# A change to a kernel

A Trainium2 kernel in Tile. Each change is traced through the code before it is run; then its result is given, and at the end why.

## The inputs

From the reference program:

~~~python
D_MODEL = 1024
BATCH = 1
SEQ = 512
DEPTH = 1
D_FF = 2816
RMS_EPS = 1e-6
N_DIR = 2
D_HYENA = 512
HYENA_ORDER = 2
HYENA_BANDS = 16
HYENA_EMB = 2 * HYENA_BANDS + 1
HYENA_FFN = 64
HYENA_MIN_DECAY = abs(math.log(1e-2)) / 1.5
HYENA_MAX_DECAY = abs(math.log(1e-2)) / 0.3
FILTER_EPS = 1e-6
D_RWKV = 512
RWKV_HEAD = 64
RWKV_HEADS = D_RWKV // RWKV_HEAD
DECAY_LORA = 64
AAA_LORA = 64
GATE_LORA = 160
GN_EPS = 64e-5
N_HY_IN = 3 * D_HYENA
N_RW_IN = 3 * D_RWKV + N_DIR * (DECAY_LORA + AAA_LORA) + GATE_LORA
N_GATE = 2 * D_MODEL
N_IN = N_HY_IN + N_RW_IN + N_GATE
DEPTH_2 = 2
N_A = DEPTH_2 // 2
N_B = DEPTH_2 - N_A
A_HEADS = 8
A_QK_DIM = D_MODEL // 2 // A_HEADS
A_V_DIM = D_MODEL // A_HEADS
A_QK_W = A_HEADS * A_QK_DIM
A_V_W = A_HEADS * A_V_DIM
A_IN_WIDTH = 2 * A_QK_W + A_V_W + 2 * A_HEADS + A_V_W
A_CHUNK = 128
B_HEADS = 8
B_Q_LORA = 384
B_KV_LORA = 256
B_NOPE = 128
B_ROPE = 64
B_V = 128
B_QBLOCK = 128
ROPE_THETA = 10000.0
D_FF_2 = 4 * D_MODEL
EPS = 1e-6
def setup_inputs(seed=0):
    out = dict(first_inputs(seed))
    for name, value in second_inputs(seed + 1).items():
        if name != "x":
            out[name + "_2"] = value
    return out
def setup_inputs(seed=0):
    import zlib
    import numpy as np
    out = dict(_drawn_inputs(seed))
    spreads = {}
    factors = {'rw_w2': 3.657,
     'rw_k_k': 5.124,
     'rw_k_a': 3.487,
     'rw_ln_w': 4.85,
     'rw_ln_b': 8.0,
     'ffn2_norm': 3.066,
     'norm_g_2': 3.071,
     'a_head_g_2': 8.0,
     'kv_ada_b_2': 3.66,
     'kv_norm_g_2': 8.0,
     'kv_latent_g_2': 8.0,
     'b_q_latent_g_2': 8.0}
    for name, (base, spread) in spreads.items():
        noise = np.random.default_rng([zlib.crc32(name.encode()), seed]).standard_normal(out[name].shape)
        drawn = base * np.exp(spread * noise) if base else spread * noise
        out[name] = __import__('jax').numpy.asarray(drawn.astype(out[name].dtype))
    for name, factor in factors.items():
        out[name] = (out[name] * factor).astype(out[name].dtype)
    return out
~~~

## The kernel

This version passes the check below. Parts that the changes do not touch are left out, as marked.

~~~python
import itertools
import math
from contextlib import ExitStack
import numpy as np
import concourse.bacc as bacc
import concourse.bass as bass
import concourse.tile as tile
from concourse import mybir
from concourse.bass_utils import run_bass_kernel_spmd
F32 = mybir.dt.float32
F32R = mybir.dt.float32r
I32 = mybir.dt.int32
AF = mybir.ActivationFunctionType
ALU = mybir.AluOpType
AX = mybir.AxisListType
PSUM = bass.MemoryType.PSUM
DRAM = bass.MemoryType.DRAM
EXP_HALF = math.exp(-0.5)
TWO_PI = 2.0 * math.pi
EVEN_ODD = np.concatenate([np.arange(0, 512, 2), np.arange(1, 512, 2)])
HALVES = (slice(0, 256), slice(256, 512))
_VECS = [
# ... lines 23 to 27 left out
_COL = {}
# ... lines 29 to 32 left out
N_COLS = _n
_CST = [
# ... lines 35 to 37 left out
_CS = {}
# ... lines 39 to 42 left out
N_CST = _n
N_EARLY = _CS["inv"]
def _columns(v):
    v = np.asarray(v).reshape(-1)
    pad = -len(v) % 128
    if pad:
        v = np.concatenate([v, np.zeros(pad, v.dtype)])
    return v.reshape(-1, 128).T
def _pad_cols(w, n):
    return np.concatenate([w, np.zeros(w.shape[:-1] + (n - w.shape[-1],), w.dtype)], axis=-1)
def _blocks(w):
    k, m = w.shape
    return np.ascontiguousarray(w.reshape(k // 128, 128, m // 128, 128).transpose(2, 1, 0, 3))
def _flat(w):
    b = _blocks(w)
    return np.ascontiguousarray(b.transpose(1, 0, 2, 3).reshape(128, -1, 128))
def _wide(w):
    k, m = w.shape
    return np.ascontiguousarray(w.reshape(k // 256, 2, 128, m // 512, 512).transpose(3, 0, 2, 1, 4))
def _constants():
    c = np.zeros((128, N_CST), np.float64)
    def put(name, v):
        v = np.asarray(v)
        c[: v.shape[0], _CS[name]: _CS[name] + v.shape[1]] = v
    i = np.arange(128)
    put("ident", np.eye(128))
    put("blk", (i[:, None] // 64 == i[None] // 64))
    same = i[:, None] // 64 == i[None] // 64
    put("tri", np.concatenate([
        same & (i[:, None] <= i[None]), same & (i[:, None] >= i[None])], 1))
    s, t = i[:, None] % 64, np.arange(64)[None]
    sign = np.where(i[:, None] < 64, -1.0, 1.0)
    put("mab", np.concatenate([sign * (s < t), sign * (s > t)], 1))
    put("mrb", np.concatenate([s <= t, s >= t], 1))
    put("i64", s == t)
    put("negt", -(EVEN_ODD / 511.0).reshape(4, 128).T)
    put("inv", np.tile((10000.0 ** (-np.arange(32) / 32.0))[:, None], (4, 1)))
    put("sgn", np.where(i // 32 % 2 == 0, -1.0, 1.0)[:, None])
    put("cmask", i[:, None] <= i[None])
    put("cneg", np.where(i[None] <= i[:, None], 0.0, -1e30))
    f, n = np.arange(256)[None], EVEN_ODD[:, None]
    half = TWO_PI * (f + 0.5) * (n + 0.5) / 1024.0
# ... lines 85 to 94 left out
def _arrays(p):
# ... lines 96 to 134 left out
    a["b_out"] = _blocks(f["b_w_out_2"][0])
    a["mlp1"] = np.stack([_blocks(w) for w in f["mlp_w1_2"]])
    a["mlp2"] = np.stack([_blocks(w) for w in f["mlp_w2_2"]])
    a["ada"] = np.concatenate([
# ... lines 139 to 151 left out
class _Pool:
    def __init__(s, K, name, side):
        s.K = K
        s.cm = K.tc.tile_pool(name=name, bufs=1, side=side, reuse_waits="tile")
        s.pool = s.cm.__enter__()
    def t(s, tag, bufs=1, dt=F32, shape=(128, 512)):
        s.K.n += 1
        return s.pool.tile(list(shape), dt, name=f"{tag}{s.K.n}", tag=tag, bufs=bufs)
    def pair(s, tag, bufs=1):
        t = s.t(tag, bufs, F32R, (128, 2, 512))
        return t[:, 0, :], t[:, 1, :]
    def load(s, tag, bufs, src, rows=128):
        t = s.t(tag, bufs)
        s.K.nc.sync.dma_start(t[0:rows, :], src)
        return t
    def close(s):
        s.cm.__exit__(None, None, None)
def _run(steps):
    for _ in steps:
        pass
def _step(side, n):
    for _ in range(n):
        next(side, None)
class _Kernel:
    NRAW, NW, NHOLD, NMM, NSM = 3, 3, 5, 4, 4
    def __init__(s, tc, nc, a, ctx):
        s.tc, s.nc, s.a, s.n = tc, nc, a, 0
        s.cp = ctx.enter_context(tc.tile_pool(name="const", bufs=1))
        s.pp = ctx.enter_context(tc.tile_pool(name="ps", bufs=1, space=PSUM))
        s.dp = ctx.enter_context(tc.tile_pool(name="dr", bufs=1, space=DRAM))
# ... lines 182 to 190 left out
    def mm(s):
        s.n += 1
        return s.pp.tile([128, 512], F32, name=f"mm{s.n}", tag="mm", bufs=s.NMM)
    def sm(s):
        s.n += 1
        return s.pp.tile([128, 512], F32, name=f"sm{s.n}", tag="sm", bufs=s.NSM)
    def const(s, shape, dt=F32):
        s.n += 1
        return s.cp.tile(list(shape), dt, name=f"c{s.n}")
    def dram(s, shape, dt=F32):
        s.n += 1
        return s.dp.tile(list(shape), dt, name=f"d{s.n}")
    def pool(s, name, side="left"):
        return _Pool(s, name, side)
    def col(s, name, k=0):
        o = _COL[name] + k
        return s.cols[:, o:o + 1]
    def cs(s, name, lo=0, hi=None):
        w, o, c = dict(_CST)[name], _CS[name], s.cst
        if o >= N_EARLY:
            o, c = o - N_EARLY, s.cst2
        return c[:, o + lo:o + (w if hi is None else hi)]
    def late(s, X):
        s.cst2 = X.t("cst2", shape=(128, N_CST - N_EARLY))
        s.nc.scalar.dma_start(s.cst2[:, :], s.a["cst"][:, N_EARLY:])
    def wload(s, ap, hold=False):
        nc = s.nc
        k = ap.shape[1]
        raw = s.wp.t("wr", s.NRAW, F32, (128, 8, 128))
        hi, lo = [(s.hp if hold else s.wp).t(n, s.NHOLD if hold else s.NW, F32R, (128, 8, 128)) for n in ("wh", "wl")]
        nc.sync.dma_start(raw[:, 0:k, :], ap)
        nc.scalar.copy(hi[:, 0:k, :], raw[:, 0:k, :])
        nc.vector.tensor_tensor(lo[:, 0:k, :], raw[:, 0:k, :], hi[:, 0:k, :].bitcast(F32), ALU.subtract)
        return hi, lo
    def split(s, src, pair, scale=None):
        nc = s.nc
        hi, lo = pair
        if scale is None:
            nc.scalar.copy(hi, src)
            nc.vector.tensor_tensor(lo, src, hi.bitcast(F32), ALU.subtract)
        else:
            nc.scalar.activation(hi, src, AF.Copy, scale=scale)
            nc.vector.scalar_tensor_tensor(lo, src, scale, hi.bitcast(F32), ALU.mult, ALU.subtract)
        return pair
    def mac(s, ps, w, x, start, stop):
        nc = s.nc
        (whi, wlo), (xhi, xlo) = w, x
        nc.tensor.matmul(ps, whi, xhi, start=start, stop=False)
        nc.tensor.matmul(ps, whi, xlo, start=False, stop=False)
        nc.tensor.matmul(ps, wlo, xhi, start=False, stop=stop)
    def linear(s, ps, ap, xs):
        n = ap.shape[1]
        parts = -(-n // 8)
        step = -(-n // parts)
        ws = [s.wload(ap[:, i:min(i + step, n)]) for i in range(0, n, step)]
        for k in range(n):
            hi, lo = ws[k // step]
            s.mac(ps, (hi[:, k % step, :], lo[:, k % step, :]), xs[k], k == 0, k == n - 1)
    def columns(s, blocks, xs, put):
        for m, ap in enumerate(blocks):
            ps = s.mm()
            s.linear(ps[:, :], ap, xs)
            put(m, slice(0, 512), ps[:, :])
    def weights(s):
        s.n += 1
        s.gp = s.pool(f"xg{s.n}", "right")
        s.xg, s.rg = [s.gp.pair("xg", 8) for _ in range(8)], s.gp.t("rg")
        s.wp = s.pool(f"w{s.n}", "right")
    def unweights(s):
        s.wp.close()
        s.gp.close()
    def hold(s, side="right"):
        s.n += 1
        s.hp = s.pool(f"hold{s.n}", side)
    def unhold(s):
        s.hp.close()
    def project(s, blocks, xs, put, then):
        ws = []
        for ts in HALVES:
            for m, ap in enumerate(blocks):
                if len(ws) == m:
                    ws.append(s.wload(ap, m < s.NHOLD))
                ps, (hi, lo) = s.mm(), ws[m]
                for k in range(len(xs)):
                    s.mac(ps[:, ts], (hi[:, k, :], lo[:, k, :]), [z[:, ts] for z in xs[k]], k == 0, k == len(xs) - 1)
                put(m, ts, ps[:, ts])
            then(ts)
    def lead(s, blocks, xs, hold=True, between=None):
        ws = [s.wload(ap, hold) for ap in blocks]
        ps = [s.mm() if hold and i < s.NMM else s.sm() for i in range(len(blocks))]
        for ts in HALVES:
            for k in range(len(xs)):
                for (hi, lo), p in zip(ws, ps):
                    s.mac(p[:, ts], (hi[:, k, :], lo[:, k, :]), [z[:, ts] for z in xs[k]], k == 0, k == len(xs) - 1)
            if between and ts == HALVES[0]:
                between()
        return ps
    def flat(s, ap):
        n, w = ap.shape[1], None
        for i in range(n):
            if i % 8 == 0:
                w = s.wload(ap[:, i:min(i + 8, n)])
            yield w[0][:, i % 8, :], w[1][:, i % 8, :]
    def wide(s, ap, xs):
        nc = s.nc
        kc = ap.shape[1]
        for n in range(ap.shape[0]):
            ps = [s.mm() for _ in range(4)]
            for i in range(kc):
                whi, wlo = [w.rearrange("p a b -> p (a b)").rearrange("p (k m) -> p k m", k=2) for w in s.wload(
                    ap[n, i].rearrange("p k (a b) -> p (k a) b", a=4))]
                for j in range(2):
                    k = 2 * i + j
                    for t in range(4):
                        ts = slice(128 * t, 128 * t + 128)
                        s.mac(ps[t][:, :], (xs[k][0][:, ts], xs[k][1][:, ts]), (whi[:, j, :], wlo[:, j, :]),
                              k == 0, k == 2 * kc - 1)
            for t in range(4):
                yield n, t, ps[t]
    def rstd(s, P, acc, n, eps=0, ones=None, tag="rs"):
        nc = s.nc
        ps = s.sm()
        nc.tensor.matmul(ps[:, :], s.ones[:, :] if ones is None else ones, acc[:, :], start=True, stop=True)
        r = P.t(tag)
        nc.scalar.activation(r[:, :], ps[:, :], AF.Sqrt, scale=1.0 / n, bias=s.eps[:, eps:eps + 1])
        nc.vector.reciprocal(r[:, :], r[:, :])
        return r
    def sumsq(s, P, acc, src, tag="sq"):
        nc = s.nc
        sq = P.t(tag, 2)
        nc.scalar.activation(sq[:, :], src, AF.Square)
        if acc is not None:
            nc.gpsimd.tensor_tensor(sq[:, :], acc[:, :], sq[:, :], ALU.add)
        return sq
    def squares(s, P, xs, ts, n, out):
        nc, acc = s.nc, [None, None]
        for k, x in enumerate(xs):
            q, eng = k % 2, (nc.vector, nc.gpsimd)[k % 2]
            sq = P.t("sa" if acc[q] is None else "sq", 4, shape=(128, 256))
# ... lines 330 to 335 left out
        ps = s.sm()
        acc = [t for t in acc if t is not None]
        for i, t in enumerate(acc):
            nc.tensor.matmul(ps[:, 0:256], s.ones[:, :], t[:, :], start=i == 0, stop=i == len(acc) - 1)
        nc.scalar.activation(out, ps[:, 0:256], AF.Sqrt, scale=1.0 / n, bias=s.eps[:, 0:1])
        nc.vector.reciprocal(out, out)
    def prep(s, P, x, gname):
        def half(ts):
            for k in range(8):
                s.split(x[k][:, ts], [z[:, ts] for z in s.xg[k]], s.col(gname, k))
            _run(s.squares(P, x, ts, 1024, s.rg[:, ts]))
        return half
    def normed(s, P, x, gname):
        nc, rs = s.nc, s.rg
        def half(ts):
            _run(s.squares(P, x, ts, 1024, rs[:, ts]))
            for k in range(8):
                t = P.t("g2", 3, shape=(128, 256))
                nc.vector.scalar_tensor_tensor(t[:, :], x[k][:, ts], s.col(gname, k), rs[:, ts], ALU.mult, ALU.mult)
                s.split(t[:, :], [z[:, ts] for z in s.xg[k]])
        return half
    def shifted(s, P, x, rs, mods, ts):
        nc = s.nc
        for k in range(8):
            t = P.t("g2", 3, shape=(128, 256))
            sc, sh = mods[0][:, k:k + 1], mods[1][:, k:k + 1]
            hi, lo = [z[:, ts] for z in s.xg[k]]
            nc.vector.scalar_tensor_tensor(t[:, :], x[k][:, ts], sc, rs[:, ts], ALU.mult, ALU.mult)
            nc.scalar.activation(hi, t[:, :], AF.Identity, bias=sh)
            nc.vector.scalar_tensor_tensor(lo, t[:, :], sh, hi.bitcast(F32), ALU.add, ALU.subtract)
    def modulated(s, P, x, mods):
        rs = P.t("rs", 2)
        def half(ts):
            _run(s.squares(P, x, ts, 1024, rs[:, ts]))
            s.shifted(P, x, rs, mods, ts)
        return rs, half
    def residual(s, P, x, y, gcol, ts):
        nc = s.nc
        rs = P.t("rs", 2)
        _run(s.squares(P, y, ts, 1024, rs[:, ts]))
        for k in range(8):
            t = P.t("g2", 3, shape=(128, 256))
            nc.vector.scalar_tensor_tensor(t[:, :], y[k][:, ts], gcol[:, k:k + 1], rs[:, ts], ALU.mult, ALU.mult)
            (nc.vector, nc.gpsimd)[k % 3 == 0].tensor_tensor(x[k][:, ts], x[k][:, ts], t[:, :], ALU.add)
    def mlp(s, X, x, l, gcol, follow, beside=None):
        nc, a = s.nc, s.a
        hs = s.xg
        first = s.lead([a["mlp1"][l, f] for f in range(5)], hs)
        s.unhold()
        P = s.pool(f"mlp{l}")
        y = [P.t("y", 8) for _ in range(8)]
        side = iter(beside() if beside else ())
        for q in range(4):
            h = []
            for f in range(8 * q, 8 * q + 8):
                if f < len(first):
                    ps = first[f]
                else:
                    ps = s.sm() if f == len(first) else s.mm()
                    s.linear(ps[:, :], a["mlp1"][l, f], hs)
                t = P.t("r", 3)
                nc.scalar.activation(t[:, :], ps[:, :], AF.Relu)
                nc.gpsimd.tensor_tensor(t[:, :], t[:, :], t[:, :], ALU.mult)
                h.append(s.split(t[:, :], P.pair("h", 8)))
                _step(side, 2 if f > 7 else 0)
            def put(m, ts, ps):
                if q == 0:
                    nc.scalar.copy(y[m][:, ts], ps)
                else:
                    nc.vector.tensor_tensor(y[m][:, ts], y[m][:, ts], ps, ALU.add)
                _step(side, 2)
            w = [a["mlp2"][l, m, :, 8 * q:8 * q + 8] for m in range(8)]
            if q < 3:
                s.columns(w, h, put)
            else:
                for _ in side:
                    pass
                s.hold()
                out, after = follow()
                def then(ts):
                    s.residual(X, x, y, gcol, ts)
                    after(ts)
                s.project(w, h, put, then)
        P.close()
        return out
    def ffn(s, X, x, wgu, wdn, follow, beside=None, rate=2, first=None, groups=(8, 7, 7)):
        nc, xg, rs = s.nc, s.xg, s.rg
        f0, first = 0, first or s.lead([wgu[f, j] for f in range(2) for j in range(2)], xg)
        s.unhold()
        P = s.pool("ffn")
        side = iter(beside() if beside else ())
        for n in groups:
            h = []
            for f in range(f0, f0 + n):
                if 2 * f < len(first):
                    pg, pu = first[2 * f:2 * f + 2]
                else:
                    pg, pu = [s.sm() if 2 * f == len(first) else s.mm() for _ in range(2)]
                    s.linear(pg[:, :], wgu[f, 0], xg)
                    s.linear(pu[:, :], wgu[f, 1], xg)
                t1, t2 = P.t("g", 2), P.t("up", 2)
                nc.vector.tensor_tensor(t1[:, :], pg[:, :], rs[:, :], ALU.mult)
                nc.scalar.activation(t1[:, :], t1[:, :], AF.Silu)
                nc.vector.tensor_tensor(t2[:, :], pu[:, :], rs[:, :], ALU.mult)
                nc.gpsimd.tensor_tensor(t1[:, :], t1[:, :], t2[:, :], ALU.mult)
                h.append(s.split(t1[:, :], P.pair("h", max(groups))))
                _step(side, rate if f > 5 else 0)
            def put(m, ts, ps):
                nc.vector.scalar_tensor_tensor(x[m][:, ts], ps, 0.5, x[m][:, ts], ALU.mult, ALU.add)
                _step(side, rate)
            w = [wdn[m, :, f0:f0 + n] for m in range(8)]
            f0 += n
            if f0 < 22:
                s.columns(w, h, put)
            else:
                for _ in side:
                    pass
                s.hold()
                out, after = follow()
                s.project(w, h, put, after)
        P.close()
        return out
def _reduce(K, ang, n):
    nc = K.nc
    big = 12582912.0
    nc.vector.tensor_scalar(n, ang, 1.0 / TWO_PI, big, ALU.mult, ALU.add)
    nc.vector.tensor_scalar(n, n, big, None, ALU.subtract)
    c1 = 6.28125
    c2 = float((np.array([TWO_PI - c1], np.float32).view(np.uint32) & np.uint32(0xFFFFF000)).view(np.float32)[0])
    c3 = float(np.float32(TWO_PI - c1 - c2))
    for c in (c1, c2, c3):
        nc.vector.scalar_tensor_tensor(ang, n, -c, ang, ALU.mult, ALU.add)
def _sin(K, ang):
    lim = 3.1415925
    K.nc.vector.tensor_scalar(ang, ang, lim, -lim, ALU.min, ALU.max)
    K.nc.scalar.activation(ang, ang, AF.Sin)
def _dft(K, P, j, shape, width=1536):
    raw = P.t("kt", shape=(128, width))[:, 0:1024]
    K.nc.sync.dma_start(raw, K.a["dft"][j])
    pair = [P.t(f"dft{j}", 2, F32R, (128, 1024)) for _ in range(2)]
    K.split(raw, [t[:, :] for t in pair])
    return [t.rearrange("p (k n) -> p k n", k=shape) for t in pair]
def _filters(K, kd):
    nc, a = K.nc, K.a
    P = K.pool("filters", "right")
# ... lines 481 to 485 left out
    ps = K.sm()
# ... lines 487 to 492 left out
    ps = K.sm()
# ... lines 494 to 500 left out
    for o in range(2):
        for hf in range(2):
# ... lines 503 to 510 left out
            for m in range(4):
# ... lines 512 to 524 left out
                for op in (ALU.add, ALU.subtract):
                    t = P.t("pqr", 2, shape=(128, 256))
                    nc.gpsimd.tensor_tensor(t[:, :], e[:, 0, :], e[:, 1, :], op)
                    pr = P.t("pq", 8, F32R, (128, 2, 256))
                    pq.append(K.split(t[:, :], (pr[:, 0, :], pr[:, 1, :])))
                yield
            yield
# ... lines 532 to 541 left out
            for f in range(2):
                eo = []
                for e in range(2):
                    ps = K.sm()
                    for ri, mat in enumerate((c0, s0)):
                        for m in range(2):
                            K.mac(ps[:, 256 * ri:256 * ri + 256], [z[:, 2 * e + m, 128 * f:128 * f + 128] for z in mat],
                                  pq[2 * (2 * e + m) + ri], m == 0, m == 1)
                    eo.append(ps)
                od, kt = P.t("od"), P.t("kt", shape=(128, 1536)).rearrange("p (j r c) -> p j r c", j=2, r=3)
                nc.scalar.copy(od[:, :], eo[1][:, :])
                for j, op in enumerate((ALU.add, ALU.subtract)):
                    nc.vector.tensor_tensor(kt[:, j, 0:2, :], eo[0].rearrange("p (r c) -> p r c", r=2),
                                            od.rearrange("p (r c) -> p r c", r=2), op)
# ... lines 556 to 561 left out
def _win_rest(K, P, ud, gd):
    nc, a = K.nc, K.a
    for m in range(12):
        ps = K.mm()
        K.linear(ps[:, :], a["w_in"][16 + m], K.xg)
        u = P.t("u", 2)
        nc.scalar.activation(u[:, :], ps[:, :], AF.Identity, scale=K.col("hcw", 12 + m), bias=K.col("hcb", m))
# ... lines 569 to 571 left out
    for m in range(16):
        ps = K.mm()
        K.linear(ps[:, :], a["w_in"][28 + m], K.xg)
        u = P.t("u", 2)
        nc.scalar.activation(u[:, :], ps[:, :], AF.Sigmoid)
        nc.sync.dma_start(gd[m], u[:, :])
def _hyena(K, P, D, mats, ud, kd, yd):
# ... lines 579 to 581 left out
    def zpair():
        Q, bufs = next(ring)
        t = Q.t("zt", bufs, F32R, (128, 2, 256))
        return t[:, 0, :], t[:, 1, :]
    def tok(src):
        for tt in range(4):
            ps = K.mm()
            o = 256 * (tt % 2) + tt // 2
            for p in range(2):
                nc.tensor.transpose(ps[:, 128 * p:128 * p + 128], src[p][:, o:o + 255:2], K.cs("ident"))
            yield tt, ps[:, 0:256]
    def spectrum(o, hf, zt):
        out = []
        for f in range(2):
# ... lines 596 to 599 left out
            for e in range(2):
                ps = K.mm()
                for ri, mat in enumerate((cm, sn)):
                    for k in range(2):
                        K.mac(ps[:, 256 * ri:256 * ri + 256], [z[:, 2 * e + k, 128 * f:128 * f + 128] for z in mat],
                              zt[2 * e + k], k == 0, k == 1)
                eo.append(ps)
            od = P.t("od")
            nc.scalar.copy(od[:, :], eo[1][:, :])
            ys = []
            for j, op in enumerate((ALU.add, ALU.subtract)):
                v, ms = P.t("v", 2), [P.t("m", 2) for _ in range(2)]
                nc.vector.tensor_tensor(v[:, :], eo[0][:, :], od[:, :], op)
                for r, m in enumerate(ms):
                    nc.vector.tensor_tensor(
                        m[:, :], v[:, :], kt[:, j, 256 * r:256 * r + 512], ALU.mult)
                for r, m in enumerate(ms):
                    nc.vector.tensor_tensor(v[:, 256 * r:256 * r + 256], m[:, 0:256], m[:, 256:512],
                                            ALU.add if r else ALU.subtract)
                ys.append(v)
            ab = []
            for op in (ALU.add, ALU.subtract):
                t = P.t("m", 2)
                nc.vector.tensor_tensor(t[:, :], ys[0][:, :], ys[1][:, :], op)
                ab.append(K.split(t[:, :], P.pair("ab", 8)))
            out.append(ab)
        return out
    def values(hf):
        u = D.t("kt", shape=(128, 1024)).rearrange("p (h t) -> p h t", h=2)
        for p in range(2):
            nc.sync.dma_start(u[:, p, :], ud[8 + 2 * hf + p])
        return [u[:, p, :] for p in range(2)]
    def channels(hf):
# ... lines 633 to 638 left out
        for tt, pt in tok([P.load("ut", 2, ud[2 * hf + p]) for p in range(2)]):
            x1t = P.t("x1t", 4, shape=(128, 256))
            nc.scalar.copy(x1t[:, :], pt)
            ps = K.mm()[:, 0:256]
            for f in range(2):
                for ri, mat in enumerate((ci, si)):
                    K.mac(ps, [z[:, f, 128 * tt:128 * tt + 128] for z in mat],
                          [z[:, 256 * ri:256 * ri + 256] for z in ab[f][tt // 2]], f + ri == 0, f + ri == 2)
            nc.vector.tensor_tensor(x1t[:, :], ps, x1t[:, :], ALU.mult)
            zt.append(K.split(x1t[:, :], zpair()))
        yield
        ab = spectrum(1, hf, zt)
        yield
        for p in range(2):
            x2 = P.load("ut", 2, ud[4 + 2 * hf + p])
            ps = K.mm()
            for e in range(2):
                for f in range(2):
                    for ri, mat in enumerate((ci, si)):
                        o = 256 * ri + 128 * p
                        K.mac(ps[:, 256 * e:256 * e + 256], [z[:, o:o + 128] for z in ab[f][e]],
                              [z[:, f, 256 * e:256 * e + 256] for z in mat], f + ri == 0, f + ri == 2)
            z = P.t("v", 2)
# ... lines 662 to 665 left out
    for _ in range(4):
        for z in steps:
            next(z, None)
def _c8(x):
    return x.rearrange("p (c t) -> p c t", c=8)
def _rwkv_in(K, P1, F, first, order, rd, sd):
    nc, a = K.nc, K.a
    c0 = F.t("c0", shape=(128, 16))
# ... lines 674 to 676 left out
    tdad = {}
    for i, m in enumerate(order):
        if i < len(first):
            ps = first[i]
        else:
            ps = K.mm()
            K.linear(ps[:, :], a["w_in"][m], K.xg)
        u = F.t(f"tdad{m}") if m in (12, 13) else P1.t("u", 2)
        nc.scalar.activation(u[:, :], ps[:, :], AF.Copy, scale=c0[:, m:m + 1])
# ... lines 686 to 709 left out
    def __init__(s, d):
        s.d = d
        s.order = list(range(8)) if d == 0 else list(range(7, -1, -1))
        s.b1, b2 = (0, 1) if d == 0 else (1, 0)
        s.r1, s.r2 = slice(32 * s.b1, 32 * s.b1 + 32), slice(32 * b2, 32 * b2 + 32)
def _rwkv_front(K, P, F, D, td, ad, rd, kd):
# ... lines 716 to 724 left out
    for p in range(4):
        r, k, kk = [F.load(n, 1, rd[j + p])[:, :] for n, j in (("lr", 0), ("lk", 4), ("lkk", 16))]
        ps = K.sm()
# ... lines 728 to 751 left out
        A, B = P.t("ar", 4, shape=(128, 8, 2, 64)), P.t("bk", 4, shape=(128, 8, 2, 64))
# ... lines 753 to 759 left out
        if d:
# ... lines 761 to 763 left out
            nc.sync.dma_start(kd[p], kr[:, :])
        D.ar.append(A)
        D.bk.append(B)
        ga, gr = P.t("ga", 4, shape=(128, 16, 64)), P.t("gr", 4, shape=(128, 16, 64))
# ... lines 768 to 801 left out
def _rwkv_back(K, P, D, rd, y0):
    nc, a, d, r1, r2 = K.nc, K.a, D.d, D.r1, D.r2
    vts, bts = [], []
    for p in range(4):
# ... lines 806 to 817 left out
        ps = K.sm()
# ... lines 819 to 821 left out
        ps = K.sm()
# ... lines 823 to 828 left out
            def u8(x):
                return x.rearrange("p (u t) -> p u t", u=8)
# ... lines 831 to 862 left out
        for c in range(8):
            for hh in range(2):
                hs = slice(64 * hh, 64 * hh + 64)
                u = 2 * c + hh
                nc.tensor.matmul(pz[hs, 64 * c:64 * c + 64], ga[0:64, u, :], gr[0:64, u, :], start=True, stop=True)
                nc.tensor.matmul(pm[hs, 64 * c:64 * c + 64], ga[0:64, u, :], bt[0:64, u, :], start=True, stop=True)
        nc.vector.tensor_tensor(A[:, :, 1, :], _c8(pz[:, :]), A[:, :, 1, :], ALU.add)
        nc.vector.tensor_tensor(A[:, :, 0, :], _c8(pm[:, :]), K.cs("i64").unsqueeze(1).to_broadcast([128, 8, 64]), ALU.add)
        vts.append(vt)
        bts.append(bt)
    st = [[None] for _ in range(4)]
    for n, c in enumerate(D.order[:-1]):
        for p in range(4):
            ps = K.sm()
            for hh in range(2):
                hs = slice(64 * hh, 64 * hh + 64)
                u = 2 * c + hh
                nc.tensor.matmul(ps[hs, 0:64], bts[p][:, u, :], vts[p][:, u, :], start=True, stop=n == 0)
                if n:
                    nc.tensor.matmul(ps[hs, 0:64], D.ar[p][hs, c, 0, :], st[p][n][hs, :], start=False, stop=True)
            z = P.t(f"st{p}", 7, shape=(128, 64))
            nc.vector.tensor_scalar(z[:, :], ps[:, 0:64], D.pc[:, 8 * p + c:8 * p + c + 1], None, ALU.mult)
            st[p].append(z)
    for p in range(4):
        ps = K.sm()
        for n, c in enumerate(D.order):
            for hh in range(2):
                hs = slice(64 * hh, 64 * hh + 64)
                u = 2 * c + hh
                nc.tensor.matmul(ps[hs, 64 * c:64 * c + 64], vts[p][:, u, :], D.gr[p][:, u, :], start=True, stop=n == 0)
                if n:
                    nc.tensor.matmul(ps[hs, 64 * c:64 * c + 64], st[p][n][hs, :], D.ar[p][hs, c, 1, :],
                                     start=False, stop=True)
        y = P.t("t1")
        if d == 0:
# ... lines 898 to 903 left out
def _rwkv_tail(K, T, p, y, rd, sd, kd):
# ... lines 905 to 912 left out
    ps = K.sm()
# ... lines 914 to 917 left out
    ps = K.sm()
    nc.tensor.matmul(ps[:, :], br[:, :], kr[:, :], start=True, stop=True)
    nc.vector.tensor_tensor(v[:, :], ps[:, :], v[:, :], ALU.mult)
    ps, r = K.sm(), T.t("rv", 2, shape=(128, 8))
# ... lines 922 to 925 left out
    gate = K.sm()
    nc.tensor.matmul(gate[:, :], g0[:, 128 * p:128 * p + 128], s0[:, :], start=True, stop=False)
    nc.tensor.matmul(gate[:, :], g1[0:32, 128 * p:128 * p + 128], s1[0:32, :], start=False, stop=True)
    ps = K.sm()
    for j in range(4):
# ... lines 931 to 936 left out
    nc.vector.tensor_tensor(z[:, :], z[:, :], gate[:, :], ALU.mult)
    K.split(z[:, :], K.xg[4 + p])
def _mixer(K, xd, kd):
    nc, a = K.nc, K.a
    gd, ud, yh, y0, rd, sd, kr = [K.dram([n, 128, 512]) for n in (16, 12, 4, 4, 20, 2, 4)]
    order = (12, 13, 4, 0, 8, 5, 1, 9, 6, 2, 10, 7, 3, 11, 14, 15)
    first = K.lead([a["w_in"][m] for m in order[:5]], K.xg)
    K.unhold()
    P1, R, F = K.pool("win", "right"), K.pool("rwkv"), K.pool("front")
    low = _rwkv_in(K, P1, F, first, order, rd, sd)
    fwd, bwd = _Dir(0), _Dir(1)
    _rwkv_front(K, R, F, fwd, *low, rd, kr)
    for _ in _rwkv_back(K, R, fwd, rd, y0):
# ... lines 950 to 952 left out
    D = K.pool("dft")
# ... lines 954 to 957 left out
    C = K.pool("conv", "right")
# ... lines 959 to 961 left out
    T = K.pool("tail")
    K.weights()
    M1 = K.pool("merge1", "right")
    for p in range(4):
        K.split(M1.load("g", 8, yh[p])[:, :], K.xg[p])
    def gated(P, j, m, name, bufs):
        g = P.load("g", bufs, gd[8 * j + m])
        ps = K.mm()
        K.linear(ps[:, :], a[name][m], K.xg[4 * j:4 * j + 4])
        nc.vector.tensor_tensor(g[:, :], g[:, :], ps[:, :], ALU.mult)
        return g
# ... lines 973 to 977 left out
    X = K.pool("x")
    K.hold("left")
    M = K.pool("merge2")
    x = [X.load("x", 8, xd[k]) for k in range(8)]
    merged = []
    for m in range(8):
        g = gated(M, 1, m, "rw_out", 3)
        nc.vector.tensor_tensor(g[:, :], g[:, :], hy[m][:, :], ALU.add)
        merged.append(K.split(g[:, :], K.xg[m] if m < 4 else M.pair("merged", 4)))
    M1.close()
    def put(m, ts, ps):
        nc.vector.tensor_tensor(x[m][:, ts], x[m][:, ts], ps, ALU.add)
    half = K.prep(X, x, "g2")
    K.project([a["w_out"][m] for m in range(8)], merged, put, half)
    M.close()
    return x, X
def _rotary(K, Y, P):
    nc = K.nc
    K.sin, K.cos = Y.t("sin"), Y.t("cos")
# ... lines 997 to 1007 left out
def _ada(K, X, mods, layer, Y=None):
    nc, a = K.nc, K.a
    P = K.pool(f"ada{layer}", "right")
# ... lines 1011 to 1015 left out
    for g4 in range(groups):
        accs = []
        for j in range(4):
            acc = P.t("acc", 4)
            for k in range(8):
# ... lines 1021 to 1028 left out
                if k % 2:
                    yield
            accs.append(acc)
        ps = K.sm()
        for j in range(4):
# ... lines 1034 to 1046 left out
    def part(i):
        return raw[:, 8 * i:8 * i + 8]
    def times(x, g, plus):
        t = X.t("modc", 9, shape=(128, 8))
        nc.vector.scalar_tensor_tensor(t[:, :], x, plus, K.cols[:, g:g + 8], ALU.add, ALU.mult)
        return t
    n = _COL["ng"] + 32 * layer
    mods.append((times(part(1), n, 1.0), part(0), times(part(2), n + 8, 0.0),
                 times(part(4), n + 16, 1.0), part(3), times(part(5), n + 24, 0.0)))
    if layer == 1:
        mods.append((times(part(7), _COL["kvg"], 1.0), part(6)))
def _mlstm(K, X, x, gcol, follow):
    nc, a = K.nc, K.a
    hs = K.xg
    first = K.lead([a["aw_g"][0]] + [a["aw_qk"][m] for m in range(4)], hs)
    K.unhold()
    P = K.pool("mlstm")
    ps = first[0]
    ig, lf, e, mn = P.t("mx", 2), P.t("wt", 2), P.t("mx", 2), P.t("wt", 2)
    fs = slice(32, 40)
# ... lines 1067 to 1070 left out
    nc.scalar.activation(e[fs, :], e[fs, :], AF.Ln, bias=1.0)
    nc.vector.tensor_scalar(mn[fs, :], lf[fs, :], 0.0, None, ALU.min)
    nc.vector.tensor_tensor(mn[fs, :], mn[fs, :], e[fs, :], ALU.subtract)
    lft = P.t("lft", shape=(128, 4, 8))
# ... lines 1075 to 1107 left out
    for m in range(8):
        if m < 4:
            ps = first[1 + m]
        else:
            ps = K.mm()
            K.linear(ps[:, :], a["aw_qk"][m], hs)
        t = P.t("qk", 8)
        nc.scalar.activation(t[:, :], ps[:, :], AF.Copy, scale=1.0 if m < 4 else 0.125)
        qk.append(t)
    vt = [P.t("v", 4, shape=(128, 8, 129)) for _ in range(4)]
    for t in range(4):
        nc.gpsimd.memset(vt[t][:, :, 128:129], 1.0)
    for n, t, ps in K.wide(a["aw_v"], hs):
        nc.scalar.copy(vt[t][:, 4 * n:4 * n + 4, 0:128], ps.rearrange("p (h e) -> p h e", h=4))
    og = []
    for m in range(8):
        ps = K.mm()
        K.linear(ps[:, :], a["aw_o"][m], hs)
        t = P.t("og", 8)
        nc.scalar.activation(t[:, :], ps[:, :], AF.Sigmoid)
        og.append(t)
    hn = [P.t("hn", 4, shape=(128, 8, 128)) for _ in range(4)]
    def finish(h0, n, small):
        den, ssq, sc = [small[:, i, 0:n, :] for i in range(3)]
        nc.vector.tensor_tensor(den, den, ent[:, h0:h0 + n, :], ALU.max)
        nc.vector.reciprocal(den, den)
        nc.vector.tensor_tensor(sc, den, den, ALU.mult)
        nc.vector.tensor_tensor(sc, sc, ssq, ALU.mult)
        nc.scalar.activation(sc, sc, AF.Sqrt, scale=1.0 / 128, bias=K.eps[:, 0:1])
        nc.vector.reciprocal(sc, sc)
        nc.vector.tensor_tensor(sc, sc, den, ALU.mult)
        for i in range(n):
            h, ps = h0 + i, K.sm()
            for t in range(4):
                nc.vector.tensor_scalar(hn[t][:, h, :], hn[t][:, h, :], sc[:, i, t:t + 1], None, ALU.mult)
                nc.tensor.transpose(ps[:, 128 * t:128 * t + 128], hn[t][:, h, :], K.cs("ident"))
            t2 = P.t("t2", 2)
            nc.vector.scalar_tensor_tensor(t2[:, :], ps[:, :], K.col("hg", h), og[h][:, :], ALU.mult, ALU.mult)
            K.split(t2[:, :], K.xg[h])
    def scores(h):
        hp = slice(64 * (h % 2), 64 * (h % 2) + 64)
        q, k = qk[h // 2], qk[4 + h // 2]
        pb = K.sm()
        nc.tensor.matmul(pb[:, :], sel[:, h, :], mp[:, :], start=True, stop=True)
        ss = []
        for j in range(4):
            o = 128 * j
            ps = K.mm()
            nc.tensor.matmul(ps[:, o:512], k[hp, o:o + 128], q[hp, o:512], start=True, stop=True)
            wt, st = P.t("wt", 2), P.t(f"ss{j}", 2, shape=(128, 512 - o))
            nc.scalar.activation(wt[:, o:512], pb[:, o:512], AF.Exp, scale=-1.0, bias=gt[:, j, h:h + 1])
            nc.vector.scalar_tensor_tensor(st[:, :], wt[:, o:512], 1.0, ps[:, o:512], ALU.min, ALU.mult)
            nc.gpsimd.tensor_tensor(st[:, 0:128], st[:, 0:128], K.cs("cmask"), ALU.mult)
            ss.append(st)
        return ss
    groups, ss, small = {0: 3, 3: 3, 6: 2}, scores(0), None
    for h in range(8):
        nxt = scores(h + 1) if h < 7 else None
        done = None
        if h in groups:
            done = (h0, groups[h0], small) if h else None
            h0, small = h, P.t("small", 2, shape=(128, 3, 4, 4))
        for t in range(4):
            ps = K.sm()
            for j in range(t + 1):
                nc.tensor.matmul(ps[:, 0:129], ss[j][:, 128 * (t - j):128 * (t - j) + 128], vt[j][:, h, :],
                                 start=j == 0, stop=j == t)
            nc.scalar.copy(hn[t][:, h, :], ps[:, 0:128])
            nc.scalar.activation(small[:, 0, h - h0, t:t + 1], ps[:, 128:129], AF.Abs)
            sq = P.t("sqh", 2, shape=(128, 128))
            nc.scalar.activation(sq[:, :], hn[t][:, h, :], AF.Square, accum_out=small[:, 1, h - h0, t:t + 1])
        ss = nxt
        if done:
            finish(*done)
    finish(h0, groups[h0], small)
    P.close()
    return _out(K, X, x, a["aw_out"], gcol, follow)
def _out(K, X, x, w, gcol, follow):
    P = K.pool("out")
    y = [P.t("y", 8) for _ in range(8)]
    K.hold()
    def put(m, ts, ps):
        K.nc.scalar.copy(y[m][:, ts], ps)
    out, after = follow()
    def then(ts):
        K.residual(X, x, y, gcol, ts)
        after(ts)
    K.project([w[m] for m in range(8)], K.xg, put, then)
    P.close()
    return out
def _mla(K, X, x, rs, mods, gcol, follow):
    nc, a = K.nc, K.a
    kva = K.lead([a["kv_a"][m] for m in (2, 3, 0, 1)], K.xg)
    for ts in HALVES:
        K.shifted(X, x, rs, mods, ts)
    K.unhold()
    P = K.pool("mla")
    def rotate(pa, pb, out):
        t = P.t("pe", 3)
        nc.vector.tensor_tensor(out, pa, K.cos[:, :], ALU.mult)
        nc.vector.tensor_tensor(t[:, :], pb, K.sin[:, :], ALU.mult)
        nc.gpsimd.tensor_tensor(out, out, t[:, :], ALU.add)
    def latent(products, gname, out):
        n, cs, rs = len(products), [], P.t("rl")
        for ps in products:
            t = P.t("lat", 3)
            nc.scalar.copy(t[:, :], ps[:, :])
            cs.append(t)
        stats = [K.squares(X, cs, ts, 128 * n, rs[:, ts]) for ts in HALVES]
        for z in stats:
            next(z)
        yield
        for z in stats:
            _run(z)
        for m in range(n):
            nc.vector.scalar_tensor_tensor(cs[m][:, :], cs[m][:, :], K.col(gname, m), rs[:, :], ALU.mult, ALU.mult)
            t = P.t("pt", 2, F32R, (128, 1280)) if n == 2 else P.t("latp", 3, F32R, (128, 1024))
            out.append(K.split(cs[m][:, :], (t[:, 0:512], t[:, 512:1024])))
    kr = P.t("kr")
    rotate(kva[0][:, :], kva[1][:, :], kr[:, :])
    ckv, cq = [], []
    steps = latent(kva[2:], "klg", ckv)
    next(steps)
    qa = K.lead([a["q_a"][m] for m in range(3)], K.xg, False, lambda: _run(steps))
    steps = latent(qa, "qlg", cq)
    next(steps)
    kn, w = [], K.flat(a["kv_n"])
    for h in range(8):
        ps = K.mm()
        for k in range(2):
            K.mac(ps[:, :], next(w), ckv[k], k == 0, k == 1)
        t = P.t("kn", 8)
        nc.scalar.copy(t[:, :], ps[:, :])
        kn.append(t)
        if h == 7:
            _run(steps)
    vt = [P.t("v", 4, shape=(128, 1024)) for _ in range(4)]
    for n, t, ps in K.wide(a["kv_v"], ckv):
        nc.scalar.copy(vt[t][:, 512 * n:512 * n + 512], ps[:, :])
    qn, w = [], K.flat(a["q_b"])
    for h in range(8):
        ps = K.mm()
        for k in range(3):
            K.mac(ps[:, :], next(w), cq[k], k == 0, k == 2)
        t = P.t("qn", 8)
        nc.scalar.copy(t[:, :], ps[:, :])
        qn.append(t)
    qa, qr = [], []
    for m in range(8):
        ps = K.mm()
        for k in range(3):
            K.mac(ps[:, :], next(w), cq[k], k == 0, k == 2)
        if m < 4:
            t = P.t("qr", 4)
            nc.scalar.copy(t[:, :], ps[:, :])
            qr.append(t)
        else:
            t = qr[m - 4]
            rotate(t[:, :], ps[:, :], t[:, :])
    scale = 192.0 ** -0.5
    def probabilities(h):
# ... lines 1269 to 1271 left out
        for t in range(4):
            n, ts = 128 * t + 128, slice(128 * t, 128 * t + 128)
            ps = K.mm()
            nc.tensor.matmul(ps[:, 0:n], qn[h][:, ts], kn[h][:, 0:n], start=True, stop=False)
            nc.tensor.matmul(ps[:, 0:n], qr[h // 2][hp, ts], kr[hp, 0:n], start=False, stop=True)
            nc.vector.tensor_tensor(ps[:, ts], ps[:, ts], K.cs("cneg"), ALU.add)
            mx, sm = P.t("mxs", 4, shape=(128, 1)), P.t("sum", 4, shape=(128, 1))
# ... lines 1279 to 1283 left out
            nc.vector.tensor_scalar(pe[:, :], pe[:, :], sm[:, :], None, ALU.mult)
            out.append(pe)
        return out
    nxt = probabilities(0)
    for h in range(8):
# ... lines 1289 to 1297 left out
        ps = K.sm()
# ... lines 1299 to 1301 left out
        nc.scalar.copy(t2[:, :], ps[:, :])
        K.split(t2[:, :], K.xg[h])
    P.close()
    return _out(K, X, x, a["b_out"], gcol, follow)
def _program(tc, nc, a, out):
    with ExitStack() as ctx:
        K = _Kernel(tc, nc, a, ctx)
        mods = []
        K.weights()
        F = K.pool("x1")
        x = [F.t("x", 8) for _ in range(8)]
        K.hold()
        gu = a["ffn1_gu"]
        for ts in HALVES:
            for k in range(8):
                nc.sync.dma_start(x[k][:, ts], a["x"][k, :, ts])
            for k in range(8):
                K.split(x[k][:, ts], [z[:, ts] for z in K.xg[k]], K.col("g1", k))
            if ts == HALVES[0]:
                ws = [K.wload(gu[f, j], True) for f in range(2) for j in range(2)]
        stats = [K.squares(F, x, ts, 1024, K.rg[:, ts]) for ts in HALVES]
        for z in stats:
            next(z)
        first = [K.mm() for _ in ws]
        for ts, z in zip(HALVES, stats):
            for (hi, lo), p in zip(ws, first):
                for k in range(8):
                    K.mac(p[:, ts], (hi[:, k, :], lo[:, k, :]), [z[:, ts] for z in K.xg[k]], k == 0, k == 7)
            _run(z)
        def mixer():
            xd, half = K.dram([8, 128, 512]), K.normed(F, x, "gm")
            def after(ts):
                half(ts)
                for k in range(8):
                    nc.sync.dma_start(xd[k, :, ts], x[k][:, ts])
            return xd, after
        kd = K.dram([2, 2, 2, 128, 1536])
        xd = K.ffn(F, x, a["ffn1_gu"], a["ffn1_dn"], mixer, lambda: _filters(K, kd), 1, first)
        F.close()
        x, X = _mixer(K, xd, kd)
        K.late(X)
        def layer0():
            rs, half = K.modulated(X, x, mods[0])
            rf = X.t("rs", 2)
            def after(ts):
                _run(K.squares(X, x, ts, 1024, rf[:, ts]))
                for k in range(8):
                    nc.vector.scalar_tensor_tensor(x[k][:, ts], x[k][:, ts], K.col("gf", k), rf[:, ts], ALU.mult, ALU.mult)
                half(ts)
            return rs, after
        def layer1():
            return K.modulated(X, x, mods[2])
        def end():
            def after(ts):
                for k in range(8):
                    nc.sync.dma_start(out[k, :, ts], x[k][:, ts])
            return None, after
        K.ffn(X, x, a["ffn2_gu"], a["ffn2_dn"], layer0, lambda: _ada(K, X, mods, 0))
        _mlstm(K, X, x, mods[0][2], lambda: K.modulated(X, x, mods[0][3:5]))
        Y = K.pool("rotary")
# ... lines 1362 to 1364 left out
        K.mlp(X, x, 1, mods[1][5], end)
        K.unhold()
        X.close()
        K.unweights()
def kernel(**inputs):
    a = _arrays(inputs)
    nc = bacc.Bacc("TRN2", target_bir_lowering=False, num_devices=1)
    aps = {k: nc.dram_tensor(k, v.shape, mybir.dt.from_np(v.dtype), kind="ExternalInput").ap() for k, v in a.items()}
    out = nc.dram_tensor("out", (8, 128, 512), F32, kind="ExternalOutput").ap()
    with tile.TileContext(nc) as tc:
        _program(tc, nc, aps, out)
    r = run_bass_kernel_spmd(nc, [a], core_ids=[0])
    y = np.asarray(r.results[0]["out"]).reshape(1024, 512)
    return np.ascontiguousarray(y.T)[None]
~~~

## The check

Each version is built for the chip and then run in the instruction-level simulator with its race detector on. The run must end, and the outputs must be finite and agree with the reference within bounds. A version can fail by a data race, a semaphore race, a deadlock, NaN or inf, wrong values, a read of memory that it has not written, or a refusal by the build. The simulator fills memory that was never written with NaN and refuses most reads of bytes that still belong to an earlier tile. Tile gives a tile its slot at its first write; tiles of one tag take their slots in the order in which the code first writes them, while other ready work may be reordered; a deadlock over slots is found when the kernel is built.

## Change 1, to the kernel above

~~~diff
--- before.py
+++ after.py
@@ -238,11 +238,11 @@
         nc.tensor.matmul(ps, whi, xhi, start=start, stop=False)
         nc.tensor.matmul(ps, whi, xlo, start=False, stop=False)
         nc.tensor.matmul(ps, wlo, xhi, start=False, stop=stop)
-    def linear(s, ps, ap, xs):
+    def linear(s, ps, ap, xs, hold=False):
         n = ap.shape[1]
         parts = -(-n // 8)
         step = -(-n // parts)
-        ws = [s.wload(ap[:, i:min(i + step, n)]) for i in range(0, n, step)]
+        ws = [s.wload(ap[:, i:min(i + step, n)], hold) for i in range(0, n, step)]
         for k in range(n):
             hi, lo = ws[k // step]
             s.mac(ps, (hi[:, k % step, :], lo[:, k % step, :]), xs[k], k == 0, k == n - 1)
@@ -264,19 +264,24 @@
         s.hp = s.pool(f"hold{s.n}", side)
     def unhold(s):
         s.hp.close()
-    def project(s, blocks, xs, put, then):
+    def project(s, blocks, xs, put, then, early=0):
         ws = []
         for ts in HALVES:
-            for m, ap in enumerate(blocks):
-                if len(ws) == m:
-                    ws.append(s.wload(ap, m < s.NHOLD))
-                ps, (hi, lo) = s.mm(), ws[m]
+            m = 0
+            while m < len(blocks):
+                n = (early or 2) if len(ws) < (early or 2) else 1
+                while len(ws) < m + n:
+                    ws.append(s.wload(blocks[len(ws)], len(ws) >= early if early else len(ws) < s.NHOLD))
+                ps = [s.mm() for _ in range(n)]
                 for k in range(len(xs)):
-                    s.mac(ps[:, ts], (hi[:, k, :], lo[:, k, :]), [z[:, ts] for z in xs[k]], k == 0, k == len(xs) - 1)
-                put(m, ts, ps[:, ts])
+                    for p, (hi, lo) in zip(ps, ws[m:m + n]):
+                        s.mac(p[:, ts], (hi[:, k, :], lo[:, k, :]), [z[:, ts] for z in xs[k]], k == 0, k == len(xs) - 1)
+                for p in ps:
+                    put(m, ts, p[:, ts])
+                    m += 1
             then(ts)
-    def lead(s, blocks, xs, hold=True, between=None):
-        ws = [s.wload(ap, hold) for ap in blocks]
+    def lead(s, blocks, xs, hold=True, between=None, early=0):
+        ws = [s.wload(ap, hold and i >= early) for i, ap in enumerate(blocks)]
         ps = [s.mm() if hold and i < s.NMM else s.sm() for i in range(len(blocks))]
         for ts in HALVES:
             for k in range(len(xs)):
@@ -380,8 +385,7 @@
     def mlp(s, X, x, l, gcol, follow, beside=None):
         nc, a = s.nc, s.a
         hs = s.xg
-        first = s.lead([a["mlp1"][l, f] for f in range(5)], hs)
-        s.unhold()
+        first = s.lead([a["mlp1"][l, f] for f in range(5)], hs, early=s.NW)
         P = s.pool(f"mlp{l}")
         y = [P.t("y", 8) for _ in range(8)]
         side = iter(beside() if beside else ())
@@ -392,7 +396,9 @@
                     ps = first[f]
                 else:
                     ps = s.sm() if f == len(first) else s.mm()
-                    s.linear(ps[:, :], a["mlp1"][l, f], hs)
+                    s.linear(ps[:, :], a["mlp1"][l, f], hs, f < 8)
+                    if f == 7:
+                        s.unhold()
                 t = P.t("r", 3)
                 nc.scalar.activation(t[:, :], ps[:, :], AF.Relu)
                 nc.gpsimd.tensor_tensor(t[:, :], t[:, :], t[:, :], ALU.mult)
@@ -415,7 +421,7 @@
                 def then(ts):
                     s.residual(X, x, y, gcol, ts)
                     after(ts)
-                s.project(w, h, put, then)
+                s.project(w, h, put, then, 2)
         P.close()
         return out
     def ffn(s, X, x, wgu, wdn, follow, beside=None, rate=2, first=None, groups=(8, 7, 7)):
@@ -1192,7 +1198,7 @@
     def then(ts):
         K.residual(X, x, y, gcol, ts)
         after(ts)
-    K.project([w[m] for m in range(8)], K.xg, put, then)
+    K.project([w[m] for m in range(8)], K.xg, put, then, K.NW)
     P.close()
     return out
 def _mla(K, X, x, rs, mods, gcol, follow):
~~~

### Trace

1. The hunks in the diff's order.
 - `linear` gets `hold`, passed to `wload`: it selects pool `hp` or `wp` for tags `wh` and `wl`.
 - `project` gets `early`. The first group takes `early or 2` blocks, later groups take one; the matmul loop interleaves a group over several `mm` banks. The pool choice becomes `len(ws) >= early if early else len(ws) < s.NHOLD`.
 - `lead` gets `early`: blocks with `i < early` go to `wp`.
 - `mlp` leads with `early=s.NW` and no longer calls `unhold` there.
 - `mlp` passes `f < 8` as `hold` and calls `unhold` after f = 7.
 - The last `project` of `mlp` passes 2.
 - `_out` passes `K.NW`.

2. Constants: `NRAW, NW, NHOLD, NMM, NSM = 3, 3, 5, 4, 4`. `wload` allocates `wh` and `wl` with `s.NHOLD if hold else s.NW` buffers. So `wp` has 3 slots per tag and `hp` has 5. `raw` always comes from `wp`, and is read only by the copy and the subtract of the same call. No later matmul holds it.

3. Does the new loop index correctly with `early=0`? At m = 0, `len(ws)` is 0, so n = 2. Blocks 0 and 1 load, and `ps` holds two tiles. After the loop over k the two puts raise m to 2. Then `len(ws)` is 2, n = 1, block 2 loads, and so on to block 7. In the second half `len(ws)` is 8, n = 1 and nothing loads. Pools: blocks 0 to 4 in `hp`, 5 to 7 in `wp`, which is 5 and 3. This fits; `ws[m:m + n]` matches `ps` in every trip.

4. Do the interleaved groups disturb each other's accumulation bits? Each `s.mm()` is a [128, 512] F32 tile, 2048 bytes, one bank. The Trainium skill's PSUM page says that a start-flagged matmul clears the bits of its whole 2 KiB bank on the quadrants written. The members of a group lie in separate banks, so a start in one leaves the others' bits set. The largest group is three, and `NMM` is four. Closed by `name=f"mm{s.n}", tag="mm", bufs=s.NMM`.

5. `_out` with `early=3`. First trip: n = 3, blocks 0, 1, 2 with `len(ws) >= 3` false, so `wp`. Then blocks 3 to 7 go to `hp`, five tiles. Each pool is exactly full, and nothing needs a slot before the second half is done with it. `then` calls `residual` and `after`; the printed follow-ups use `squares` and `shifted` and load no weights. This call fits.

6. `mlp`'s lead: five blocks, i = 0, 1, 2 in `wp`, i = 3, 4 in `hp`. Then f = 5, 6, 7 call `linear` with `hold` true. `mlp1` blocks have n = 8, so parts = 1, step = 8 and one `wload` each. That gives five `hp` tiles in all, beside older ones from `_out` whose matmuls precede these in code and do not depend on them. After f = 7 comes `s.unhold()`, and f = 8 uses `wp`. No read of an `hp` tile is written after the close.

7. Could the side work meet the open hold pool? `_ada` opens a pool on the right at its first `next`. `_step(side, 2 if f > 7 else 0)` makes no `next` for f = 0 to 7, and the first `put` comes after f = 7. The hold pool is closed by then, so the order on the right side is kept.

8. The last `project` of `mlp`, `early=2`, eight blocks from `w = [... for m in range(8)]`. By hand:
 - m = 0: n = 2; blocks 0 and 1, `0 >= 2` and `1 >= 2` false: `wp`, two of three slots.
 - m = 2: block 2, `2 >= 2` true: `hp` slot 1.
 - m = 3, 4, 5, 6: blocks 3 to 6: `hp` slots 2 to 5.
 - m = 7: block 7, `7 >= 2` true: a sixth `hp` tile for `wh` and for `wl`.
 The pool was opened afresh by `s.hold()` just before, and its tags have 5 buffers.

9. Is one of the five older tiles free when block 7 is loaded? The list `ws` keeps all eight pairs, and the second pass over `HALVES` reads `ws[m:m + 1]` for m = 0..7. Blocks 2 to 6 therefore each have matmuls in the half `slice(256, 512)`. A slot is released only after every access of its tile. So block 7's `nc.scalar.copy(hi...)` must wait at least for a second-half matmul of one of blocks 2 to 6.

10. Could a reordering run that matmul first? The second-half product of block 2 writes a new `mm` tile. The `mm` tiles are first written in code order: first half blocks 0 to 7, then second half blocks 0, 1, 2. Block 7's first-half tile must get its first write before any second-half tile does. That first write is `matmul(ps, whi, xhi)` with `whi` from block 7. The chain is: block 7's `hi` write waits for a held slot; the slot waits for a second-half matmul of a block 2 to 6; that waits for the first write of block 7's first-half tile; that reads block 7's `hi`. This is a cycle.

11. Does anything else open a slot? The third `wp` slot is not reachable, since the choice for index 7 is `hold=True`. `unhold` comes only after `mlp` returns, in `K.mlp(X, x, 1, mods[1][5], end)` followed by `K.unhold()`. That printed call certainly reaches q = 3 and `s.project(w, h, put, then, 2)`. The omitted lines of `_program` are not needed.

12. Is it a stale read instead? That would need block 7 to overwrite the slot before the second-half reads. The release depends on all accesses of the tile, so the write is held back and the wait never ends.

13. Weighing: grouping, bank use, `_out` and the moved `unhold` close. The final `mlp` projection asks for six live tiles in five slots, on every schedule, because all eight weights are kept over both halves. The forecast is a deadlock over slots of `wh` and `wl` in the hold pool, found when the kernel is built, before any value is computed.

Verdict before the run: it deadlocks (chance of passing: 3 in 100).

### Result

The version deadlocked.

~~~text
DeadlockException: Deadlock detected!
Tile wh3078_18217 (needed by I-18220, InstTensorCopy from kernel.py::222) is waiting for a slot of tag 'wh' of pool 'hold3047' (bufs=5); all of that tag's slots are held by wh3058_18057, wh3062_18089, wh3066_18121, wh3070_18153, wh3074_18185.
Tile wr3165_18691 (needed by I-18694, InstDMACopy from kernel.py::221) is waiting for a slot of tag 'wr' of pool 'w1373' (bufs=3); all of that tag's slots are held by wr3077_18216, wr3159_18679, wr3162_18685.
If the tiles on a line above must be live at the same time, raise bufs= for their tag or give some of them another tag.
  line 1380, in kernel: with tile.TileContext(nc) as tc:
~~~

## Trying a fix

Steps 8 to 10 found this: `wh3078` is block 7 of the last `mlp` projection, and `wh3058`, `wh3062`, `wh3066`, `wh3070` and `wh3074` are blocks 2 to 6. Passing 2 puts six of eight blocks in `hold3047`; passing `s.NW` gives three and five.

~~~diff
--- before.py
+++ after.py
@@ -422,5 +422,5 @@
                     s.residual(X, x, y, gcol, ts)
                     after(ts)
-                s.project(w, h, put, then, 2)
+                s.project(w, h, put, then, s.NW)
         P.close()
         return out
~~~

Blocks 0 to 2 fill the three `wp` slots and blocks 3 to 7 the five held ones, so no load waits for the second half. The first group takes three of four `mm` banks, and the pools keep their sizes. The `wr` wait should vanish with the cycle, as `wr3077` belongs to block 7. `_out` already uses this split. The main risk is a fault hidden behind the deadlock, likely around the moved `unhold`, but that looks small. Chance of passing: 90 in 100.

The patched version passed the check.

The pass confirms that three and five tiles fit and that no second fault shows in the check; the patched version was not run on a chip. The patch cures the fault. It gives up the first group of two in the last `mlp` projection: three blocks now interleave, leaving one `mm` bank outside the group. Grouping in `_out` and the later `unhold` stay. No other printed call needs mending.

## Why change 1 failed

What decides is the build's slot rule: a tile keeps its slot until its last use, and tiles of one tag are first written in code order. All eight pairs live into the second half, so each pool's share must not exceed its buffers. Before the change, `m < s.NHOLD` protected this call: it gave `hp` five blocks and `wp` three, whatever the caller.

On a chip. The build stops while the instructions are being ordered, so no program exists and nothing reaches a chip.

The trace in hindsight. The forecast made before the first run was right, with the right cause. Steps 8 to 10 decided it and hold. Step 11 used the printed call with `end`. The message also has a later tile, `wr3165`, waiting behind this point, while nothing printed after the call with `end` loads weights, so the projection it names likely belongs to an earlier `mlp` call, whose line is left out; both calls would run the same `project` line. The patched version keeps the grouped loop, `_out` with `K.NW`, and the later `unhold`, so its pass agrees with steps 3 to 7 as far as the build and simulator go. It tested them together, and the default `early=0` path of step 3 only through `ffn` and `_mixer`.

To carry over. When a change splits weights that stay live over two passes between two pools, count the tiles each pool gets for every value of the split argument, and compare with its buffers. Here eight blocks fit 3 + 5 slots only if `early` is 3 or the default rule is used.
